# Rebalancing buffers and moving the second-half residual ahead of the embedding projection in the output-projection stage, with a different issue queue for the gated loads and a smaller DMA scratch

A Trainium2 kernel in Tile, reviewed for correctness before it was run.

## The reference

~~~python
import jax, jax.numpy as jnp
from jax import lax
import numpy as np
D_MODEL = 2048
BATCH = 1
SEQ = 512
DEPTH = 1
PLE_DIM = 256
MIX_WIDTH = D_MODEL
HG_KEY = 128
HG_VAL = 128
HG_WIDTH = MIX_WIDTH // 2
HG_HEADS = HG_WIDTH // HG_KEY
ATT_HEAD_DIM = 128
ATT_WIDTH = MIX_WIDTH - HG_WIDTH
ATT_HEADS = ATT_WIDTH // ATT_HEAD_DIM
DILATED_BRANCHES = ((128, 1), (512, 4), (2048, 16))
ATT_BLOCK = 128
CHUNK = 64
D_FF = 5632
CONV_WIDTH = 3
EPS = 1e-6
IN_SIZES = (HG_WIDTH, HG_WIDTH, HG_WIDTH, HG_WIDTH, ATT_WIDTH, ATT_WIDTH, ATT_WIDTH)
IN_COLS = sum(IN_SIZES)
kernel_name = 'hymba_style_hgrn2_dilated_attn_trunk'
def rms_norm(x, w):
    x32 = x.astype(jnp.float32)
    y = x32 * lax.rsqrt(jnp.mean(x32 * x32, axis=-1, keepdims=True) + EPS)
    return (y * w.astype(jnp.float32)).astype(x.dtype)
def hgrn2_mixer(q_raw, f_raw, i_raw, g_raw, lb, norm_w):
    B, S, _ = q_raw.shape
    f32 = jnp.float32
    q = jax.nn.silu(q_raw.astype(f32)).reshape(B, S, HG_HEADS, HG_KEY)
    lbh = lb.astype(f32).reshape(HG_HEADS, HG_KEY)
    f = lbh + (1.0 - lbh) * jax.nn.sigmoid(f_raw.astype(f32).reshape(B, S, HG_HEADS, HG_KEY))
    k = 1.0 - f
    logf = jnp.log(f)
    v = i_raw.astype(f32).reshape(B, S, HG_HEADS, HG_VAL)
    n_chunks = S // CHUNK
    def to_chunks(t):
        return t.reshape(B, n_chunks, CHUNK, HG_HEADS, t.shape[-1]).transpose(1, 0, 3, 2, 4)
    qc, kc, vc = to_chunks(q), to_chunks(k), to_chunks(v)
    bc = jnp.cumsum(to_chunks(logf), axis=3)
    causal = jnp.tril(jnp.ones((CHUNK, CHUNK), dtype=bool))
    def step(state, xs):
        qt, kt, vt, bt = xs
        inter = jnp.einsum('bhck,bhkv->bhcv', qt * jnp.exp(bt), state)
        rel = bt[:, :, :, None, :] - bt[:, :, None, :, :]
        decay = jnp.exp(jnp.where(causal[:, :, None], rel, -jnp.inf))
        scores = jnp.einsum('bhtk,bhsk,bhtsk->bhts', qt, kt, decay)
        intra = jnp.einsum('bhts,bhsv->bhtv', scores, vt)
        b_last = bt[:, :, -1, :]
        new_state = jnp.exp(b_last)[..., None] * state + jnp.einsum(
            'bhsk,bhsv->bhkv', kt * jnp.exp(b_last[:, :, None, :] - bt), vt)
        return new_state, inter + intra
    s0 = jnp.zeros((B, HG_HEADS, HG_KEY, HG_VAL), f32)
    _, oc = lax.scan(step, s0, (qc, kc, vc, bc))
    o = oc.transpose(1, 0, 3, 2, 4).reshape(B, S, HG_HEADS, HG_VAL)
    o = o * lax.rsqrt(jnp.mean(o * o, axis=-1, keepdims=True) + EPS)
    o = o.reshape(B, S, HG_WIDTH) * norm_w.astype(f32) * jax.nn.silu(g_raw.astype(f32))
    return o.astype(q_raw.dtype)
def dilated_branch(q, k, v, window, dilation):
    B, Sp, H, E = q.shape
    span = window // dilation
    nb = Sp // dilation // ATT_BLOCK
    def to_blocks(t):
        return t.reshape(B, nb, ATT_BLOCK, dilation, H, E).transpose(0, 3, 4, 1, 2, 5)
    def with_prev(t):
        prev = jnp.pad(t[:, :, :, :-1], ((0, 0), (0, 0), (0, 0), (1, 0), (0, 0), (0, 0)))
        return jnp.concatenate([prev, t], axis=4)
    qb = to_blocks(q)
    kw, vw = with_prev(to_blocks(k)), with_prev(to_blocks(v))
    s = jnp.einsum('brhnqe,brhnke->brhnqk', qb, kw) * (E ** -0.5)
    qi = jnp.arange(ATT_BLOCK)[:, None]
    kj = jnp.arange(2 * ATT_BLOCK)[None, :]
    dist = ATT_BLOCK + qi - kj
    blk = jnp.arange(nb)[:, None, None]
    valid = (dist >= 0) & (dist <= span) & ((blk > 0) | (kj >= ATT_BLOCK)[None])
    s = jnp.where(valid, s, -jnp.inf)
    lse = jax.nn.logsumexp(s, axis=-1)
    o = jnp.einsum('brhnqk,brhnke->brhnqe', jnp.exp(s - lse[..., None]), vw)
    o = o.transpose(0, 3, 4, 1, 2, 5).reshape(B, Sp, H, E)
    lse = lse.transpose(0, 3, 4, 1, 2).reshape(B, Sp, H)
    return o, lse
def dilated_attention_mixer(q_raw, k_raw, v_raw):
    B, S, _ = q_raw.shape
    unit = ATT_BLOCK * max(d for _, d in DILATED_BRANCHES)
    Sp = -(-S // unit) * unit
    def prep(t):
        t = t.astype(jnp.float32).reshape(B, S, ATT_HEADS, ATT_HEAD_DIM)
        return jnp.pad(t, ((0, 0), (0, Sp - S), (0, 0), (0, 0)))
    q, k, v = prep(q_raw), prep(k_raw), prep(v_raw)
    branches = [dilated_branch(q, k, v, w, d) for w, d in DILATED_BRANCHES]
    outs = jnp.stack([o for o, _ in branches])
    lses = jnp.stack([l for _, l in branches])
    wts = jax.nn.softmax(lses, axis=0)
    o = jnp.einsum('nbsh,nbshe->bshe', wts, outs)[:, :S]
    return o.reshape(B, S, ATT_WIDTH).astype(q_raw.dtype)
def conv_gated_mlp(u, w_up, conv_w, conv_b, w_down):
    S = u.shape[1]
    up = u @ w_up
    pad = jnp.pad(up, ((0, 0), (CONV_WIDTH - 1, 0), (0, 0)))
    up = conv_b + sum(pad[:, j:j + S] * conv_w[j] for j in range(CONV_WIDTH))
    gate, val = jnp.split(up, 2, axis=-1)
    return (jax.nn.gelu(gate, approximate=True) * val) @ w_down
def setup_inputs(seed: int = 0) -> dict:
    key = jax.random.key(seed)
    ks = jax.random.split(key, 20)
    f32 = jnp.float32
    def nrm(k, shape, scale):
        return jax.random.normal(k, shape, f32) * scale
    def gain(k, shape):
        return 1.0 + 0.05 * jax.random.normal(k, shape, f32)
    L = DEPTH
    return {
        'x': nrm(ks[0], (BATCH, SEQ, D_MODEL), 1.0),
        'p': nrm(ks[1], (DEPTH, BATCH, SEQ, PLE_DIM), 1.0),
        'ln_mix_pre': gain(ks[2], (L, D_MODEL)),
        'w_in': nrm(ks[3], (L, D_MODEL, IN_COLS), D_MODEL ** -0.5),
        'lb_logits': nrm(ks[4], (L, HG_WIDTH), 0.1),
        'hgrn_norm': gain(ks[5], (L, HG_WIDTH)),
        'w_out': nrm(ks[6], (L, MIX_WIDTH, D_MODEL), MIX_WIDTH ** -0.5),
        'ln_mix_post': gain(ks[7], (L, D_MODEL)),
        'ln_ffn_pre': gain(ks[8], (L, D_MODEL)),
        'w_up': nrm(ks[9], (L, D_MODEL, 2 * D_FF), D_MODEL ** -0.5),
        'conv_w': nrm(ks[10], (L, CONV_WIDTH, 2 * D_FF), CONV_WIDTH ** -0.5),
        'conv_b': nrm(ks[11], (L, 2 * D_FF), 0.02),
        'w_down': nrm(ks[12], (L, D_FF, D_MODEL), D_FF ** -0.5),
        'ln_ffn_post': gain(ks[13], (L, D_MODEL)),
        'w_pe': nrm(ks[14], (L, PLE_DIM, D_MODEL), PLE_DIM ** -0.5),
        'w_pg': nrm(ks[15], (L, D_MODEL, D_MODEL), D_MODEL ** -0.5),
    }
def reference(x, p, ln_mix_pre, w_in, lb_logits, hgrn_norm, w_out, ln_mix_post,
              ln_ffn_pre, w_up, conv_w, conv_b, w_down, ln_ffn_post, w_pe, w_pg):
    lb_all = jnp.cumsum(jax.nn.softmax(lb_logits.astype(jnp.float32), axis=0), axis=0)
    lb_all = lb_all - lb_all[0]
    split_at = [int(c) for c in np.cumsum(IN_SIZES)[:-1]]
    h = x
    for l in range(DEPTH):
        u = rms_norm(h, ln_mix_pre[l])
        hq, hf, hi, hg, aq, ak, av = jnp.split(u @ w_in[l], split_at, axis=-1)
        o_rec = hgrn2_mixer(hq, hf, hi, hg, lb_all[l], hgrn_norm[l])
        o_att = dilated_attention_mixer(aq, ak, av)
        mixed = jnp.concatenate([o_rec, o_att], axis=-1) @ w_out[l]
        h = h + rms_norm(mixed, ln_mix_post[l])
        y = conv_gated_mlp(rms_norm(h, ln_ffn_pre[l]), w_up[l], conv_w[l], conv_b[l], w_down[l])
        h = h + rms_norm(y, ln_ffn_post[l])
        h = h + (p[l] @ w_pe[l]) * jax.nn.sigmoid(h @ w_pg[l])
    return h
_drawn_inputs = setup_inputs
def setup_inputs(seed=0):
    import zlib
    import numpy as np
    out = dict(_drawn_inputs(seed))
    spreads = {}
    factors = {'conv_b': 3.571}
    for name, (base, spread) in spreads.items():
        noise = np.random.default_rng([zlib.crc32(name.encode()), seed]).standard_normal(out[name].shape)
        drawn = base * np.exp(spread * noise) if base else spread * noise
        out[name] = __import__('jax').numpy.asarray(drawn.astype(out[name].dtype))
    for name, factor in factors.items():
        out[name] = (out[name] * factor).astype(out[name].dtype)
    return out
~~~

## The kernel before

This version passed the check below.

Parts that the change does not touch are left out, as marked.

~~~python
from contextlib import ExitStack
import numpy as np
import concourse.bass as bass
import concourse.tile as tile
from concourse import mybir
from concourse.masks import make_identity
from concourse._compat import with_exitstack
F32 = mybir.dt.float32
F32R = mybir.dt.float32r
BF16 = mybir.dt.bfloat16
I32 = mybir.dt.int32
AF = mybir.ActivationFunctionType
ALU = mybir.AluOpType
PSUM = bass.MemoryType.PSUM
P = 128
S = 512
D = 2048
TT = S // P
KB = D // P
DFF = 5632
NFB = DFF // P
HG = 8
AH = 8
CH = 64
EPS = 1e-6
SCALE = P ** -0.5
F_MIN = 4e-18
# ... lines 28 to 47 left out
def trunk(ctx, tc, x, p, ln_mix_pre, w_in, lb_logits, hgrn_norm, w_out, ln_mix_post,
# ... lines 49 to 51 left out
    PRI_W = 4000
    PRI_E = 2000
    PACE_A = 18
    const = ctx.enter_context(tc.tile_pool(name="const", bufs=1))
    rawp = ctx.enter_context(tc.tile_pool(name="rawp", bufs=2))
    splitp = ctx.enter_context(tc.tile_pool(name="splitp", bufs=4))
    slots = ctx.enter_context(tc.tile_pool(name="slots", bufs=1))
    mix_dram = tc.dram_tile([HG + AH, P, S], F32, name="mix_dram")
    h_dram = tc.dram_tile([S, D], F32, name="h_dram")
    g_dram = tc.dram_tile([NFB, P, S], F32, name="g_dram")
    pe_dram = tc.dram_tile([S, D], F32, name="pe_dram")
    ident = const.tile([P, P], F32, name="ident")
    make_identity(nc, ident)
    neg_half = const.tile([P, TT], F32, name="neg_half")
    nc.gpsimd.memset(neg_half, -0.5)
    def power(dst, ss, n, count):
        nc.gpsimd.tensor_scalar(ss, ss, 1.0 / count, EPS, op0=ALU.mult, op1=ALU.add)
        nc.gpsimd.tensor_tensor(dst, ss, neg_half[:, :n], op=ALU.pow)
    def act_slot(tag, name, tokens=S):
        return slots.tile([P, D // tokens, 2, tokens], F32R, tag=tag, name=name)
    steps = []
    pace = [24]
    passed = [0]
    def step():
        try:
            next(steps[0])
        except StopIteration:
            steps.pop(0)
    def tick(products):
        passed[0] += products
        if passed[0] >= pace[0]:
            passed[0] = 0
            if steps:
                step()
    def drain():
        while steps:
            step()
    def staggered(a, b):
        for _ in a:
            yield
            next(b, None)
        yield
        yield from b
    loaded = {}
    def load_unit(w, r0, c0, nk, ncol, name):
        raw = rawp.tile([P, nk, ncol], F32, tag="raw", name=f"raw_{name}")
        nc.sync.dma_start(raw, w[r0 : r0 + nk * P, c0 : c0 + ncol].rearrange("(k p) n -> p k n", p=P))
        loaded[name] = raw
    def weight_unit(w, r0, c0, nk, ncol, name, pri=PRI_W):
# ... lines 101 to 104 left out
        for k0 in range(0, nk, step):
            hi = splitp.tile([P, step, ncol], F32R, tag="hi", name=f"hi_{name}_{k0}")
            lo = splitp.tile([P, step, ncol], F32R, tag="lo", name=f"lo_{name}_{k0}")
# ... lines 108 to 111 left out
    def project_cols(w, c0, nblk, act, pool, name, tok=slice(0, S), ps=None, pri=PRI_W):
        if ps is None:
            ps = [pool.tile([P, S], F32, tag="acc", name=f"ps_{name}_{b}") for b in range(nblk)]
        nk = 16 // nblk
        for u in range(KB // nk):
            for k0, kstep, hi, lo in weight_unit(w, u * nk * P, c0, nk, nblk * P, f"{name}_{u}", pri):
                for b in range(nblk):
                    cols = slice(b * P, (b + 1) * P)
                    for i in range(kstep):
                        kb = u * nk + k0 + i
                        ah, al = (a[:, tok] for a in act(kb))
                        o = ps[b][:, tok]
                        nc.tensor.matmul(o, hi[:, i, cols], ah, start=kb == 0, stop=False)
                        nc.tensor.matmul(o, hi[:, i, cols], al, start=False, stop=False)
                        nc.tensor.matmul(o, lo[:, i, cols], ah, start=False, stop=kb == KB - 1)
                tick(3 * kstep * nblk * (tok.stop - tok.start) // S)
        return ps
    def project_rows(w, r0, c0, nkb, act, toks, pool, name, tag="acc", unit=4, units=None, ps=None):
        if ps is None:
            ps = [pool.tile([P, S], F32, tag=tag, name=f"ps_{name}_{t}") for t in range(len(toks))]
        if act is not None:
            toks = [(act, c) for c in toks]
        for u in units or range(nkb // unit):
            for k0, kstep, hi, lo in weight_unit(w, r0 + u * unit * P, c0, unit, S, f"{name}_{u}"):
                for t, (view, cols) in enumerate(toks):
                    for i in range(kstep):
                        kb = u * unit + k0 + i
                        ah, al = view(kb)
                        nc.tensor.matmul(ps[t], ah[:, cols], hi[:, i, :], start=kb == 0, stop=False)
                        nc.tensor.matmul(ps[t], ah[:, cols], lo[:, i, :], start=False, stop=False)
                        nc.tensor.matmul(ps[t], al[:, cols], hi[:, i, :], start=False, stop=kb == nkb - 1)
                    tick(3 * kstep)
        return ps
# ... lines 145 to 151 left out
    C_Q, C_F, C_I, C_G = 0, 1024, 2048, 3072
    C_AQ, C_AK, C_AV = 4096, 5120, 6144
    uT = [act_slot(f"A{i}", f"uT{i}") for i in range(4)]
    acc = ctx.enter_context(tc.tile_pool(name="acc", bufs=4, space=PSUM))
    aux = ctx.enter_context(tc.tile_pool(name="aux", bufs=4, space=PSUM))
    cols_c = const.tile([P, 4 * 2 * NFB], F32, name="cols_c")
    conv_c = cols_c.rearrange("p (j c) -> p j c", j=4)
    lb_c = const.tile([P, HG], F32, name="lb_c")
    oml_c = const.tile([P, HG], F32, name="oml_c")
    norm_c = const.tile([P, HG], F32, name="norm_c")
    zeros = const.tile([P, S], BF16, name="zeros")
    nc.gpsimd.memset(zeros, 0.0)
    ones = const.tile([P, P], F32R, name="ones")
    nc.vector.tensor_scalar(ones, ident, 0.0, 1.0, op0=ALU.mult, op1=ALU.add)
    with tc.tile_pool(name="pre", bufs=2) as pre:
        ln_b = pre.tile([P, D], F32, bufs=1, name="ln_b")
        xts = []
        for t in range(TT):
            xt = pre.tile([P, D], F32, tag="xt", bufs=4, name=f"xt{t}")
            for c in range(0, D, D if t else S):
                w = D if t else S
                nc.sync.dma_start(xt[:, c : c + w], x[0, t * P : (t + 1) * P, c : c + w])
            xts.append(xt)
            if t == 0:
                for c in range(0, D, S):
                    nc.sync.dma_start(ln_b[:, c : c + S], ln_mix_pre[0:1, c : c + S].partition_broadcast(P))
            if t < 2:
                load_unit(w_in[0], t * S, C_I, 4, S, f"hi0_{t}")
        for t in range(TT):
            xs = pre.tile([P, D], F32, tag="xs", name=f"xs{t}")
            ss = pre.tile([P, 1], F32, tag="ss", name=f"ss{t}")
            rs = pre.tile([P, 1], F32, tag="rs", name=f"rs{t}")
            if t == 0:
                s4 = pre.tile([P, 4], F32, bufs=1, name="s4")
# ... lines 186 to 193 left out
            for g in range(ahead):
                gg = slice(g * S, (g + 1) * S)
                xl[g] = pre.tile([P, S], F32, tag="xl", bufs=6, name=f"xl{t}_{g}")
                nc.gpsimd.tensor_tensor(xl[g], xts[t][:, gg], ln_b[:, gg], op=ALU.mult)
            power(rs, ss, 1, D)
            for g in range(4):
# ... lines 200 to 206 left out
                ps = aux.tile([P, 4, P], F32, tag="aux", name=f"xtr{t}_{g}")
# ... lines 208 to 211 left out
        hrow = pre.tile([2 * HG, P], F32, bufs=1, name="hrow")
        nc.sync.dma_start(hrow[0:HG, :], lb_logits.rearrange("a (h k) -> (a h) k", k=P))
        nc.sync.dma_start(hrow[HG : 2 * HG, :], hgrn_norm.rearrange("a (h k) -> (a h) k", k=P))
        hps = aux.tile([P, S], F32, tag="aux", name="hps")
        nc.tensor.transpose(hps[:, : 2 * HG], hrow, ident[: 2 * HG, : 2 * HG])
        nc.vector.tensor_copy(norm_c, hps[:, HG : 2 * HG])
        lg = pre.tile([P, HG], F32, bufs=1, name="lg")
        nc.vector.tensor_copy(lg, hps[:, :HG])
        dl = pre.tile([P, HG], F32, bufs=1, name="dl")
        nc.vector.tensor_tensor(dl, lg, lg, op=ALU.subtract)
        nc.scalar.activation(dl, dl, AF.Exp)
        inv = pre.tile([P, HG], F32, bufs=1, name="inv")
# ... lines 224 to 227 left out
        crow = pre.tile([2 * NFB, 4, P], F32, bufs=1, name="crow")
        for j in range(3):
            nc.sync.dma_start(crow[:, j, :], conv_w[0, j, :].rearrange("(c k) -> c k", k=P))
        nc.sync.dma_start(crow[:, 3, :], conv_b[0, :].rearrange("(c k) -> c k", k=P))
        cps = aux.tile([P, 4, 2 * NFB], F32, tag="aux", name="cps")
        for j in range(4):
# ... lines 234 to 236 left out
    with tc.tile_pool(name="hg", bufs=2) as hg:
        reset = hg.tile([P, S], F32, bufs=1, name="reset")
        nc.gpsimd.memset(reset, 1.0)
        nc.gpsimd.memset(reset.rearrange("p (c k) -> p c k", k=CH)[:, :, 0:1], 0.0)
        lmask = hg.tile([P, c_level.shape[1]], I32, bufs=1, name="lmask")
        nc.sync.dma_start(lmask, c_level)
        def evac_v(grp):
            ps = project_rows(w_in[0], 0, C_I + grp * 512, KB, u_act, full, acc, f"hi{grp}")
            vs = []
            for t in range(TT):
                v = hg.tile([P, 4, P], F32, tag="v", bufs=8, name=f"hv{grp}_{t}")
                with tc.high_priority(PRI_E):
                    nc.scalar.copy(v.rearrange("p a b -> p (a b)"), ps[t])
                vs.append(v)
            return vs
        def evac_q(pr):
            ps = project_cols(w_in[0], C_Q + pr * 256, 2, u_act, acc, f"hq{pr}")
            res = []
            for j in range(2):
                q = hg.tile([P, S], F32, tag="q", bufs=3, name=f"q{pr}_{j}")
                with tc.high_priority(PRI_E):
                    sg = hg.tile([P, S], F32, tag="sg", bufs=3, name=f"qs{pr}_{j}")
                    nc.scalar.activation(sg, ps[j], AF.Sigmoid)
                    nc.vector.tensor_tensor(q, ps[j], sg, op=ALU.mult)
                res.append(q)
            return res
        def evac_g(pr):
            ps = project_cols(w_in[0], C_G + pr * 256, 2, u_act, acc, f"hg{pr}")
            res = []
            for j in range(2):
                hh = pr * 2 + j
                g = hg.tile([P, S], F32, tag="g", bufs=3, name=f"g{pr}_{j}")
                with tc.high_priority(PRI_E):
                    sg = hg.tile([P, S], F32, tag="sg", bufs=3, name=f"gs{pr}_{j}")
                    nc.scalar.activation(sg, ps[j], AF.Sigmoid)
                    nc.vector.scalar_tensor_tensor(g, ps[j], norm_c[:, hh : hh + 1], sg, op0=ALU.mult, op1=ALU.mult)
                res.append(g)
            return res
        def evac_f(pr):
            ps = project_cols(w_in[0], C_F + pr * 256, 2, u_act, acc, f"hf{pr}")
            res = []
            for j in range(2):
                hh = pr * 2 + j
                k = hg.tile([P, S], F32, tag="k", bufs=3, name=f"k{pr}_{j}")
                b = hg.tile([P, S], F32, tag="b", bufs=3, name=f"b{pr}_{j}")
                with tc.high_priority(PRI_E):
                    f = hg.tile([P, S], F32, tag="sg", bufs=3, name=f"fs{pr}_{j}")
# ... lines 284 to 288 left out
                    nc.vector.tensor_tensor_scan(b, reset, f, 0.0, op0=ALU.mult, op1=ALU.add)
                res.append((k, b))
            return res
        def mix(hh, q, k, b, g, vs):
# ... lines 293 to 295 left out
            qk = hg.tile([P, S], F32, tag="qk", bufs=1, name=f"{n}_qk")
            qkh = hg.tile([P, S], F32R, tag="qkh", bufs=1, name=f"{n}_qkh")
            qkl = hg.tile([P, S], F32R, tag="qkl", bufs=1, name=f"{n}_qkl")
            nc.gpsimd.tensor_tensor(qk, q, k, op=ALU.mult)
            nc.scalar.copy(qkh, qk)
            nc.gpsimd.tensor_tensor(qkl, qk, qkh.bitcast(F32), op=ALU.subtract)
            d = hg.tile([P, 2, S], F32, tag="d", bufs=1, name=f"{n}_d2")
            bv = b.rearrange("p (a e) -> p a e", e=4)
# ... lines 304 to 310 left out
            dps = aux.tile([P, TT, P], F32, tag="aux", name=f"{n}_dps")
            dpf = dps.rearrange("p a b -> p (a b)")
            nc.tensor.matmul(dpf, ones, qkh, start=True, stop=False)
            nc.tensor.matmul(dpf, ones, qkl, start=False, stop=True)
            sc = hg.tile([P, TT, P], F32, tag="sc", bufs=2, name=f"{n}_sc")
            nc.vector.tensor_tensor(sc, ident.unsqueeze(1).to_broadcast([P, TT, P]), dps, op=ALU.mult)
            sps = aux.tile([P, TT, P], F32, tag="aux", name=f"{n}_s2")
# ... lines 318 to 321 left out
            for h in RADIX4:
                nb, blk = S // (4 * h), 4 * h
                zk = hg.tile([P, S], F32, tag="zk", bufs=2, name=f"{n}_zk{h}")
                zq = hg.tile([P, nb, 6 * h], F32, tag="zq", bufs=2, name=f"{n}_zq{h}")
# ... lines 326 to 350 left out
                for t2 in range(0, TT, 2):
                    sps = aux.tile([P, 2, 6 * 32], F32, tag="aux", name=f"{n}_r{h}_{t2}")
# ... lines 353 to 367 left out
            e = hg.tile([P, 2, S], F32, tag="e", bufs=2, name=f"{n}_e")
            ec = hg.tile([P, S // CH], F32, tag="ec", name=f"{n}_ec")
# ... lines 370 to 380 left out
            xps = aux.tile([P, TT, CH], F32, tag="aux", name=f"{n}_x")
# ... lines 382 to 391 left out
            et = hg.tile([P, TT], F32, tag="et", name=f"{n}_et")
            nc.vector.tensor_tensor(et, ecv[:, :, 0], ecv[:, :, 1], op=ALU.mult)
            yield
            kps = aux.tile([P, 3, P], F32, tag="aux", name=f"{n}_k")
            for t in range(3):
                nc.tensor.transpose(kps[:, t, :], ke[:, full[t]], ident)
            kT = hg.tile([P, 3, P], F32, tag="kT", bufs=1, name=f"{n}_kT")
            nc.scalar.copy(kT, kps)
            yield
            vps = aux.tile([P, 3, P], F32, tag="aux", name=f"{n}_kv")
            for t in range(3):
                nc.tensor.matmul(vps[:, t, :], kT[:, t, :], vs[t][:, hl, :], start=True, stop=True)
            state = hg.tile([P, 3, P], F32, tag="state", bufs=2, name=f"{n}_state")
# ... lines 405 to 410 left out
            ops = aux.tile([P, TT, P], F32, tag="aux", name=f"{n}_o")
            nc.tensor.matmul(ops.rearrange("p a b -> p (a b)"), zeros[:, :P], zeros, start=True, stop=True)
            for t in range(TT):
                nc.tensor.matmul(
                    ops[:, t, :], sc[:, t, :], vs[t][:, hl, :], start=False, stop=t == 0, skip_group_check=True
                )
                if t:
                    nc.tensor.matmul(
                        ops[:, t, :], qe[:, full[t]], state[:, t - 1, :], start=False, stop=True, skip_group_check=True
                    )
            ss = hg.tile([P, TT], F32, tag="ss", name=f"{n}_ss")
            rs = hg.tile([P, TT], F32, tag="rs", name=f"{n}_rs")
            on = hg.tile([P, TT, P], F32, tag="on", bufs=2, name=f"{n}_on")
# ... lines 424 to 429 left out
            tps = aux.tile([P, TT, P], F32, tag="aux", name=f"{n}_t")
            for t in range(TT):
                nc.tensor.transpose(tps[:, t, :], on[:, t, :], ident)
            og = hg.tile([P, S], F32, tag="og", bufs=1, name=f"{n}_og")
            nc.vector.tensor_tensor(og, tps.rearrange("p a b -> p (a b)"), g, op=ALU.mult)
            nc.gpsimd.dma_start(mix_dram[hh], og)
        vs = None
        for pr in range(HG // 2):
# ... lines 438 to 440 left out
            fs = evac_f(pr)
            gs = evac_g(pr)
            drain()
            steps.append(
                staggered(*(mix(pr * 2 + j, qs[j], fs[j][0], fs[j][1], gs[j], vs) for j in range(2)))
            )
        pace[0] = 12
# ... lines 448 to 450 left out
    slots_b = ctx.enter_context(tc.tile_pool(name="slots_b", bufs=1))
    def b_slot(i, name, tokens=S):
        return slots_b.tile([P, D // tokens, 2, tokens], F32R, tag=f"B{i}", name=name)
    with tc.tile_pool(name="at", bufs=2) as at:
        dmask = at.tile([P, S], F32, bufs=1, name="dmask")
        nc.sync.dma_start(dmask, c_dist)
        def evac_plain(c0, nm, tag):
            ps = project_cols(w_in[0], c0, 2, u_act, acc, nm)
            res = []
            for j in range(2):
                r = at.tile([P, 2, S], F32R, tag=tag, bufs=3, name=f"{nm}_{j}")
                with tc.high_priority(PRI_E):
                    split_to(r[:, 0, :], r[:, 1, :], ps[j])
                res.append(r)
            return res
        def attend(heads, qs, ks, vs, direct):
            home = [("A2", slots), ("A3", slots)] if direct else [("B0", slots_b), ("B1", slots_b)]
            pTs = [
                pl.tile([P, 2, 13, P], F32R, tag=tag, name=f"a{h}_pT") for h, (tag, pl) in zip(heads, home)
            ]
            sms = {}
            def scores(t):
                w = (t + 1) * P
                for h, q, k in zip(heads, qs, ks):
                    n = f"a{h}"
                    sps = aux.tile([P, S], F32, tag="aux", name=f"{n}_s{t}")
                    o = sps[:, :w]
                    nc.tensor.matmul(o, q[:, 0, full[t]], k[:, 0, :w], start=True, stop=False)
                    nc.tensor.matmul(o, q[:, 0, full[t]], k[:, 1, :w], start=False, stop=False)
                    nc.tensor.matmul(o, q[:, 1, full[t]], k[:, 0, :w], start=False, stop=True)
                    sm = at.tile([P, S], F32, tag="sm", bufs=4, name=f"{n}_sm{t}")
                    st = at.tile([P, 4], F32, tag="st", bufs=8, name=f"{n}_st{t}")
# ... lines 483 to 493 left out
            def turn(t):
                for h, pT in zip(heads, pTs):
                    tps = aux.tile([P, TT, P], F32, tag="aux", name=f"a{h}_t{t}")
# ... lines 497 to 507 left out
            for h, pT in zip(heads, pTs):
                n = f"a{h}"
                ops = aux.tile([P, S], F32, tag="aux", name=f"{n}_o")
# ... lines 511 to 522 left out
                else:
                    og = at.tile([P, S], F32, tag="sm", bufs=4, name=f"{n}_og")
                    nc.scalar.copy(og, ops)
                    nc.gpsimd.dma_start(mix_dram[HG + h], og)
        def load_mix():
            for c in range(7):
                st = at.tile([P, 2, S], F32, tag="mst", bufs=2, name=f"mst{c}")
                nc.sync.dma_start(st, mix_dram[c * 2 : (c + 1) * 2].rearrange("h p t -> p h t"))
                r = slice((c % 4) * 2, (c % 4) * 2 + 2)
                for th in range(2):
# ... lines 533 to 535 left out
        for pr in range(AH // 2):
            if pr % 2 == 0:
                ps = av_first if pr == 0 else project_rows(w_in[0], 0, C_AV + 512, KB, u_act, full, acc, "av1")
                vs = []
                for t in range(TT):
                    v = at.tile([P, 2, S], F32R, tag="v", bufs=4, name=f"av{pr}_{t}")
                    with tc.high_priority(PRI_E):
                        split_to(v[:, 0, :], v[:, 1, :], ps[t])
                    vs.append(v)
            qs = evac_plain(C_AQ + pr * 256, f"aq{pr}", "q")
            ks = evac_plain(C_AK + pr * 256, f"ak{pr}", "k")
            drain()
            last = pr == AH // 2 - 1
            if last:
                mixT = [
                    [b_slot(i, f"mT0_{i}", 256) for i in range(2)],
                    [act_slot(f"A{i}", f"mT1_{i}", 256) for i in range(2)],
                ]
                load_mix()
            steps.append(attend([pr * 2, pr * 2 + 1], qs, ks, vs, last))
        m_toks = [(slot_view(mixT[t // 2], 8), half[t % 2]) for t in range(TT)]
        pace[0] = PACE_A
# ... lines 558 to 560 left out
        project_rows(w_out[0], 0, 0, KB, None, m_toks, acc, "wo0", units=range(3, 4), ps=ps_wo)
    H8 = KB // 2
    def split_pair(pool, src, ncol, name):
        hi = splitp.tile([P, H8, ncol], F32R, tag="hi", name=f"hi_{name}")
        lo = splitp.tile([P, H8, ncol], F32R, tag="lo", name=f"lo_{name}")
        nc.scalar.copy(hi, src)
        nc.vector.tensor_tensor(lo, src, hi.bitcast(F32), op=ALU.subtract)
        return hi, lo
    a4_pool = ExitStack()
    a4p = a4_pool.enter_context(tc.tile_pool(name="a4p", bufs=1))
    ua = {}
    with tc.tile_pool(name="wo", bufs=2) as wo:
        def row(src, n, name):
            r = wo.tile([P, S], F32, tag="ln", bufs=6, name=f"{name}{n}")
            nc.sync.dma_start(r, src[0:1, n * S : (n + 1) * S].partition_broadcast(P))
            return r
        lnp = [row(ln_mix_post, n, "lnp") for n in range(4)]
        y = [wo.tile([P, D], F32, tag="y", bufs=4, name=f"y{t}") for t in range(TT)]
        sq = [wo.tile([P, 8], F32, tag="sq", bufs=4, name=f"sq{t}") for t in range(TT)]
        st = [wo.tile([P, 4], F32, tag="st", bufs=4, name=f"st{t}") for t in range(TT)]
        cut = [slice(n * S, (n + 1) * S) for n in range(4)]
        k1, k2 = slice(0, D // 2), slice(D // 2, D)
        def evac(ps, ts, n):
            for p_, t in zip(ps, ts):
                with tc.high_priority(PRI_E):
                    junk = wo.tile([P, S], BF16, tag="junk", bufs=1, name=f"jk{t}_{n}")
                    nc.scalar.activation(junk, p_, AF.Square, accum_out=sq[t][:, n : n + 1])
                    nc.vector.tensor_tensor(y[t][:, cut[n]], p_, lnp[n], op=ALU.mult)
        def turn_half(src, dst, t, name):
            for c in range(2):
                ps = aux.tile([P, 4, P], F32, tag="aux", name=f"{name}{c}")
                for i in range(4):
                    nc.tensor.transpose(ps[:, i, :], src[:, (c * 4 + i) * P : (c * 4 + i + 1) * P], ident)
                r = slice(c * 4, c * 4 + 4)
                split_to(dst[:, r, 0, half[t % 2]], dst[:, r, 1, half[t % 2]], ps)
        def residual(ts):
            for t in ts:
                nc.vector.tensor_reduce(st[t][:, 0:1], sq[t][:, 0:4], axis=mybir.AxisListType.X, op=ALU.add)
                power(st[t][:, 1:2], st[t][:, 0:1], 1, D)
            for t in ts:
                for n in range(4):
                    xp = wo.tile([P, S], F32, tag="xp", bufs=2, name=f"xp{t}_{n}")
                    nc.scalar.dma_start(xp, x[0, t * P : (t + 1) * P, cut[n]])
                    nc.vector.scalar_tensor_tensor(
                        y[t][:, cut[n]], y[t][:, cut[n]], st[t][:, 1:2], xp, op0=ALU.mult, op1=ALU.add
                    )
                    junk = wo.tile([P, S], BF16, tag="junk", bufs=1, name=f"jh{t}_{n}")
                    nc.scalar.activation(junk, y[t][:, cut[n]], AF.Square, accum_out=sq[t][:, 4 + n : 5 + n])
                nc.scalar.dma_start(h_dram[t * P : (t + 1) * P, :], y[t])
                nc.vector.tensor_reduce(st[t][:, 2:3], sq[t][:, 4:8], axis=mybir.AxisListType.X, op=ALU.add)
                power(st[t][:, 3:4], st[t][:, 2:3], 1, D)
# ... lines 612 to 617 left out
        def first_half():
            yield from residual((0, 1))
            for t in (0, 1):
                scale(t, (0, 1))
                yield
                turn_half(y[t][:, k1], ua[1], t, f"u1t{t}")
                scale(t, (2, 3))
                yield
                turn_half(y[t][:, k2], ua[2], t, f"u2t{t}")
        def second_half():
            yield from residual((2, 3))
            for t in (2, 3):
                scale(t, (2, 3, 0, 1))
            for t in (2, 3):
                turn_half(y[t][:, k2], ua[3], t, f"u3t{t}")
                nc.vector.tensor_tensor(y[t - 2][:, k1], y[t - 2][:, k1], y[t][:, k1], op=ALU.subtract)
                nc.vector.tensor_tensor(y[t][:, k1], y[t][:, k2], y[t][:, k1], op=ALU.subtract)
                turn_half(y[t - 2][:, k1], ua[5], t, f"u5t{t}")
                nc.vector.scalar_tensor_tensor(
                    y[t][:, k2], y[t - 2][:, k1], -1.0, y[t][:, k2], op0=ALU.mult, op1=ALU.subtract
                )
                turn_half(y[t][:, k2], ua[6], t, f"u6t{t}")
                nc.vector.scalar_tensor_tensor(
                    y[t - 2][:, k2], y[t][:, k2], -1.0, y[t - 2][:, k2], op0=ALU.mult, op1=ALU.subtract
                )
                yield
            for t in (2, 3):
                turn_half(y[t][:, k1], ua[7], t, f"u7t{t}")
            for t in (2, 3):
                turn_half(y[t - 2][:, k2], ua[4], t, f"u4t{t}")
        whole = 2
        for n in range(whole):
            if n:
                ps_wo = project_rows(w_out[0], 0, n * S, KB, None, m_toks, acc, f"wo{n}")
            evac(ps_wo, range(TT), n)
        lnf = []
        for n in range(whole, 4):
            ps = project_rows(w_out[0], 0, n * S, KB, None, m_toks[:2], acc, f"wo{n}_0")
            evac(ps, (0, 1), n)
        ua[1], ua[2] = act_slot("A2", "ua1", 256), act_slot("A3", "ua2", 256)
        lnf = [row(ln_ffn_pre, n, "lnf") for n in range(4)]
        steps.append(first_half())
        step()
        pace[0] = 12
        for n in range(whole, 4):
            ps = project_rows(w_out[0], 0, n * S, KB, None, m_toks[2:], acc, f"wo{n}_1")
            evac(ps, (2, 3), n)
        drain()
        pace[0] = 24
        pT = act_slot("A1", "pT")
        for t in range(TT):
            pt = wo.tile([P, 256], F32, tag="pt", name=f"pt{t}")
            nc.sync.dma_start(pt, p[0, 0, t * P : (t + 1) * P, :])
            ps = aux.tile([P, 4, P], F32, tag="aux", name=f"ptr{t}")
            for i in range(2):
                nc.tensor.transpose(ps[:, i, :], pt[:, full[i]], ident)
            split_to(pT[:, 0:2, 0, full[t]], pT[:, 0:2, 1, full[t]], ps[:, 0:2, :])
        p_act = slot_view([pT], 4)
        for n in range(4):
            pe = project_rows(w_pe[0], 0, n * S, 2, p_act, full, acc, f"pe{n}", unit=2)
            for t in range(TT):
                with tc.high_priority(PRI_E):
                    pv = wo.tile([P, S], F32, tag="xp", bufs=2, name=f"pv{t}_{n}")
                    nc.scalar.copy(pv, pe[t])
                    nc.gpsimd.dma_start(pe_dram[t * P : (t + 1) * P, cut[n]], pv)
        ua[3], ua[5] = b_slot(0, "ua3", 256), b_slot(1, "ua5", 256)
        ua[6], ua[7] = act_slot("A0", "ua6", 256), act_slot("A1", "ua7", 256)
        ua[4] = a4p.tile([P, H8, 2, 256], F32R, name="ua4")
        steps.append(second_half())
        drain()
    with tc.tile_pool(name="ml", bufs=2) as ml:
        HT = 2 * P
        def load_group(j):
            raws = []
            for k in range(2):
                r = (ml if j % 2 else rawp).tile([P, H8, 2, P], F32, tag="raw", bufs=2, name=f"raw_u{j}_{k}")
                for i, c in enumerate((j * P, DFF + j * P)):
                    nc.sync.dma_start(
                        r[:, :, i, :],
                        w_up[0, k * H8 * P : (k + 1) * H8 * P, c : c + P].rearrange("(k p) n -> p k n", p=P),
                    )
                raws.append(r)
            return raws
        def operands(j):
            r1, r2 = load_group(j)
            w11, w12, w21, w22 = r1[:, :, 0, :], r1[:, :, 1, :], r2[:, :, 0, :], r2[:, :, 1, :]
            s5 = ml.tile([P, H8, P], F32, tag="s5", name=f"s5_{j}")
# ... lines 705 to 718 left out
        def product(o, ops, i, first):
            hi, lo = ops[i]
            for kb in range(H8):
                ah, al = ua[i][:, kb, 0, :], ua[i][:, kb, 1, :]
                nc.tensor.matmul(o, hi[:, kb, :], ah, start=first and kb == 0, stop=False, skip_group_check=True)
                nc.tensor.matmul(o, hi[:, kb, :], al, start=False, stop=False, skip_group_check=True)
                nc.tensor.matmul(o, lo[:, kb, :], ah, start=False, stop=kb == H8 - 1, skip_group_check=True)
        def partial(src, nm):
            r = ml.tile([P, HT], F32, tag=nm[:2], bufs=2, name=nm)
# ... lines 728 to 730 left out
        class Group:
            def __init__(self, j):
                self.j, self.ops = j, operands(j)
                self.cu = [ml.tile([P, S], F32, tag="cu", bufs=4, name=f"cu{j}_{i}") for i in range(2)]
                self.a = acc.tile([P, S], F32, tag="acc", name=f"psa_{j}")[:, :HT]
                self.b = aux.tile([P, S], F32, tag="aux", name=f"psb_{j}")[:, :HT]
# ... lines 737 to 742 left out
            def middle(self):
                j = self.j
                self.c = acc.tile([P, S], F32, tag="acc", name=f"psc_{j}")[:, :HT]
                product(self.a, self.ops, 6, False)
                u2 = partial(self.a, f"ub{j}")
                product(self.c, self.ops, 5, True)
                product(self.a, self.ops, 7, False)
                u3 = partial(self.a, f"uc{j}")
                with tc.high_priority(PRI_E):
                    nc.vector.tensor_tensor(self.cu[1][:, HT:], u3, self.c, op=ALU.add)
                self.u2 = u2
            def end(self):
                product(self.c, self.ops, 3, False)
                with tc.high_priority(PRI_E):
                    nc.vector.tensor_tensor(self.cu[0][:, HT:], self.u2, self.c, op=ALU.add)
                product(self.a, self.ops, 4, False)
                with tc.high_priority(PRI_E):
                    nc.scalar.copy(self.cu[1][:, :HT], self.a)
            def gate(self):
                j, t = self.j, []
                for i, c in enumerate((j, NFB + j)):
                    src = self.cu[i]
                    r = ml.tile([P, S], F32, tag="cv", bufs=5, name=f"cv{j}_{i}")
# ... lines 766 to 769 left out
                    if i == 0:
                        nc.scalar.activation(r, r, AF.Gelu_apprx_tanh)
                    t.append(r)
                nc.vector.scalar_tensor_tensor(t[1], t[1], -1.0, t[0], op0=ALU.mult, op1=ALU.mult)
                nc.gpsimd.dma_start(g_dram[j], t[1])
        nc.vector.tensor_scalar(conv_c[:, 3, NFB:], conv_c[:, 3, NFB:], -1.0, None, op0=ALU.mult)
        now = Group(0)
# ... lines 777 to 789 left out
    ytail = ctx.enter_context(tc.tile_pool(name="ytail", bufs=1))
    yacc = ytail.tile([P, TT, D], F32, name="yacc")
    with tc.tile_pool(name="fin", bufs=2) as fin:
        lno_b = fin.tile([P, D], F32, bufs=1, name="lno_b")
        nc.sync.dma_start(lno_b, ln_ffn_post[0:1, :].partition_broadcast(P))
        homes = {"A": act_slot, "B": lambda tag, name: b_slot(int(tag[1:]), name)}
        def load_gated(q, tag):
            gt = homes[tag[0]](tag, f"gT{q}")
            for c in range(2):
                gs = fin.tile([P, 2, S], F32, tag="gs", bufs=2, name=f"gs{q}_{c}")
                nc.sync.dma_start(gs, g_dram[q * 4 + c * 2 : q * 4 + c * 2 + 2].rearrange("b p t -> p b t"))
                r = slice(c * 2, c * 2 + 2)
                split_to(gt[:, r, 0, :], gt[:, r, 1, :], gs)
            return gt
        def accumulate(ps, t, n, part):
            nn = slice(n * 512, (n + 1) * 512)
            with tc.high_priority(PRI_E):
                if part == 0:
                    nc.scalar.copy(yacc[:, t, nn], ps)
                else:
                    nc.vector.tensor_tensor(yacc[:, t, nn], yacc[:, t, nn], ps, op=ALU.add)
        parts = (
            (range(0, 6), ("A2", "A3", "B0", "B1", "A1", "A0")),
            (range(6, 9), ("A2", "A3", "B0")),
            (range(9, 11), ("A1", "A0")),
        )
        def finish(t):
            st = fin.tile([P, 8], F32, tag="st", name=f"fst{t}")
            hps = []
            for n in range(4):
                nn = slice(n * 512, (n + 1) * 512)
                hp = fin.tile([P, S], F32, tag="hp", bufs=4, name=f"hp{t}_{n}")
                nc.sync.dma_start(hp, h_dram[t * P : (t + 1) * P, nn])
                hps.append(hp)
            for n in range(4):
                nn = slice(n * 512, (n + 1) * 512)
                junk = fin.tile([P, S], BF16, tag="junk", bufs=1, name=f"fj{t}_{n}")
# ... lines 827 to 830 left out
            for n in range(4):
# ... lines 832 to 834 left out
                nc.vector.scalar_tensor_tensor(yv, yv, st[:, 5:6], lno_b[:, nn], op0=ALU.mult, op1=ALU.mult)
                nc.gpsimd.tensor_tensor(yv, yv, hp, op=ALU.add)
                if n:
                    turn(t, n - 1)
                yield
            turn(t, 3)
        def turn(t, n):
            ps = aux.tile([P, 4, P], F32, tag="aux", name=f"h2t{t}_{n}")
# ... lines 843 to 859 left out
        h2T = [
            [act_slot("A2", "h2T0_0", 256), act_slot("A3", "h2T0_1", 256)],
            [b_slot(0, "h2T1_0", 256), b_slot(1, "h2T1_1", 256)],
        ]
        q0 = parts[2][0][0]
        for th in range(2):
            if th == 1:
                steps.extend([finish(0), finish(1)])
                pace[0] = 12
            for g in range(2):
# ... lines 870 to 879 left out
        def gate_out(pg, ts, n):
            nn = slice(n * S, (n + 1) * S)
            for p_, t in zip(pg, ts):
                pv = fin.tile([P, S], F32, tag="pv", bufs=3, name=f"pv{t}_{n}")
                nc.sync.dma_start(pv, pe_dram[t * P : (t + 1) * P, nn])
                with tc.high_priority(PRI_E):
                    sg = fin.tile([P, S], F32, tag="hp" if n else "sg", bufs=4 if n else 2, name=f"sg{t}_{n}")
                    nc.scalar.activation(sg, p_, AF.Sigmoid)
                    nc.vector.tensor_tensor(sg, sg, pv, op=ALU.mult)
                    nc.vector.tensor_tensor(sg, sg, yacc[:, t, nn], op=ALU.add)
                    (nc.sync if n == 3 else nc.gpsimd).dma_start(out[0, t * P : (t + 1) * P, nn], sg)
        for n in range(4):
            if n == 0:
                steps.extend([finish(2), finish(3)])
                pace[0] = 12
                pg = project_rows(w_pg[0], 0, 0, KB, None, h_toks[:2], acc, "pg0_0")
# ... lines 896 to 901 left out
                pg = project_rows(w_pg[0], 0, n * S, KB, None, h_toks, acc, f"pg{n}")
                gate_out(pg, range(TT), n)
_INS = [
    "x", "p", "ln_mix_pre", "w_in", "lb_logits", "hgrn_norm", "w_out", "ln_mix_post", "ln_ffn_pre",
    "w_up", "conv_w", "conv_b", "w_down", "ln_ffn_post", "w_pe", "w_pg",
]
def kernel(**inputs):
    import concourse.bacc as _bacc
    from concourse.bass_utils import run_bass_kernel_spmd as _run
    nc = _bacc.Bacc("TRN2", target_bir_lowering=False, num_devices=1, dynamic_dma_scratch_size=8192)
    arrays, args = {}, []
    consts = {"c_dist": dist_mask(), "c_level": level_masks()}
    for name in _INS + list(consts):
        a = np.ascontiguousarray(inputs[name] if name in inputs else consts[name])
        arrays[f"in_{name}"] = a
        args.append(nc.dram_tensor(f"in_{name}", a.shape, mybir.dt.from_np(a.dtype), kind="ExternalInput").ap())
    args.append(nc.dram_tensor("out_0", (1, S, D), F32, kind="ExternalOutput").ap())
    with tile.TileContext(nc) as tc:
        trunk(tc, *args)
# ... lines 921 to 923 left out
~~~

## The change

The change starts the residual and norm work for token tiles 2 and 3 as soon as the output projection is evacuated, so that it overlaps the small `w_pe` projection instead of following it. The residual input loads get a deeper buffer of their own, and the `pe` evacuation moves to a separate tag. The space comes from one fewer `ln` row, a single `pt` buffer and half of the software-DMA scratch. The gated activations are loaded through the GpSimd queue, which leaves the sync queue to the weights.

~~~diff
--- before.py
+++ after.py
@@ -570,9 +570,9 @@
     a4p = a4_pool.enter_context(tc.tile_pool(name="a4p", bufs=1))
     ua = {}
     with tc.tile_pool(name="wo", bufs=2) as wo:
         def row(src, n, name):
-            r = wo.tile([P, S], F32, tag="ln", bufs=6, name=f"{name}{n}")
+            r = wo.tile([P, S], F32, tag="ln", bufs=5, name=f"{name}{n}")
             nc.sync.dma_start(r, src[0:1, n * S : (n + 1) * S].partition_broadcast(P))
             return r
         lnp = [row(ln_mix_post, n, "lnp") for n in range(4)]
         y = [wo.tile([P, D], F32, tag="y", bufs=4, name=f"y{t}") for t in range(TT)]
@@ -598,9 +598,9 @@
                 nc.vector.tensor_reduce(st[t][:, 0:1], sq[t][:, 0:4], axis=mybir.AxisListType.X, op=ALU.add)
                 power(st[t][:, 1:2], st[t][:, 0:1], 1, D)
             for t in ts:
                 for n in range(4):
-                    xp = wo.tile([P, S], F32, tag="xp", bufs=2, name=f"xp{t}_{n}")
+                    xp = wo.tile([P, S], F32, tag="xp", bufs=4, name=f"xp{t}_{n}")
                     nc.scalar.dma_start(xp, x[0, t * P : (t + 1) * P, cut[n]])
                     nc.vector.scalar_tensor_tensor(
                         y[t][:, cut[n]], y[t][:, cut[n]], st[t][:, 1:2], xp, op0=ALU.mult, op1=ALU.add
                     )
@@ -663,11 +663,17 @@
             ps = project_rows(w_out[0], 0, n * S, KB, None, m_toks[2:], acc, f"wo{n}_1")
             evac(ps, (2, 3), n)
         drain()
         pace[0] = 24
+        ua[3], ua[5] = b_slot(0, "ua3", 256), b_slot(1, "ua5", 256)
+        ua[6] = act_slot("A0", "ua6", 256)
+        ua[4] = a4p.tile([P, H8, 2, 256], F32R, name="ua4")
+        late = second_half()
+        for _ in range(2):
+            next(late)
         pT = act_slot("A1", "pT")
         for t in range(TT):
-            pt = wo.tile([P, 256], F32, tag="pt", name=f"pt{t}")
+            pt = wo.tile([P, 256], F32, tag="pt", bufs=1, name=f"pt{t}")
             nc.sync.dma_start(pt, p[0, 0, t * P : (t + 1) * P, :])
             ps = aux.tile([P, 4, P], F32, tag="aux", name=f"ptr{t}")
             for i in range(2):
                 nc.tensor.transpose(ps[:, i, :], pt[:, full[i]], ident)
@@ -676,15 +682,13 @@
         for n in range(4):
             pe = project_rows(w_pe[0], 0, n * S, 2, p_act, full, acc, f"pe{n}", unit=2)
             for t in range(TT):
                 with tc.high_priority(PRI_E):
-                    pv = wo.tile([P, S], F32, tag="xp", bufs=2, name=f"pv{t}_{n}")
+                    pv = wo.tile([P, S], F32, tag="pv", bufs=2, name=f"pv{t}_{n}")
                     nc.scalar.copy(pv, pe[t])
                     nc.gpsimd.dma_start(pe_dram[t * P : (t + 1) * P, cut[n]], pv)
-        ua[3], ua[5] = b_slot(0, "ua3", 256), b_slot(1, "ua5", 256)
-        ua[6], ua[7] = act_slot("A0", "ua6", 256), act_slot("A1", "ua7", 256)
-        ua[4] = a4p.tile([P, H8, 2, 256], F32R, name="ua4")
-        steps.append(second_half())
+        ua[7] = act_slot("A1", "ua7", 256)
+        steps.append(late)
         drain()
     with tc.tile_pool(name="ml", bufs=2) as ml:
         HT = 2 * P
         def load_group(j):
@@ -796,9 +800,9 @@
         def load_gated(q, tag):
             gt = homes[tag[0]](tag, f"gT{q}")
             for c in range(2):
                 gs = fin.tile([P, 2, S], F32, tag="gs", bufs=2, name=f"gs{q}_{c}")
-                nc.sync.dma_start(gs, g_dram[q * 4 + c * 2 : q * 4 + c * 2 + 2].rearrange("b p t -> p b t"))
+                nc.gpsimd.dma_start(gs, g_dram[q * 4 + c * 2 : q * 4 + c * 2 + 2].rearrange("b p t -> p b t"))
                 r = slice(c * 2, c * 2 + 2)
                 split_to(gt[:, r, 0, :], gt[:, r, 1, :], gs)
             return gt
         def accumulate(ps, t, n, part):
@@ -907,9 +911,9 @@
 ]
 def kernel(**inputs):
     import concourse.bacc as _bacc
     from concourse.bass_utils import run_bass_kernel_spmd as _run
-    nc = _bacc.Bacc("TRN2", target_bir_lowering=False, num_devices=1, dynamic_dma_scratch_size=8192)
+    nc = _bacc.Bacc("TRN2", target_bir_lowering=False, num_devices=1, dynamic_dma_scratch_size=4096)
     arrays, args = {}, []
     consts = {"c_dist": dist_mask(), "c_level": level_masks()}
     for name in _INS + list(consts):
         a = np.ascontiguousarray(inputs[name] if name in inputs else consts[name])
~~~

## The check

The check is the build for the chip, then a run in the instruction-level simulator with its race detector on. The run must end, and the outputs must be finite and agree with the reference within bounds. The ways it can end:

A. it passes
B. a data race: two accesses to the same memory (SBUF, PSUM or DRAM) that nothing orders, a PSUM bank conflict among them
C. a semaphore race: a wait that different increments can meet, or an increment or clear that is not ordered with a wait and can change what the wait sees
D. deadlock or hang: instructions wait on each other for ever, whether the build finds the cycle, the simulator stops, or the run times out
E. NaN or inf turns up in an output or on the way
F. wrong values: finite, but they differ from the reference by more than the check allows
G. a read of memory that was never written or still holds another tile's data, or an access out of bounds
H. the build refuses the kernel: no space, an operand or instruction that the hardware rules do not allow, or a check of the builder such as low-precision accumulation
I. the chip stops the program with an error

## The review, before the run

**SBUF space (the tightest count).** Per partition, the `wo` pool changes as follows:
- `ln` 6→5 is −2 KiB.
- `xp` 2→4 is +4 KiB.
- The new `pv` tag with two buffers is +4 KiB.
- `pt` 2→1 is −1 KiB.

The net is +5120 B, and halving the scratch returns 4096 B, so at least 1024 B of old slack is needed.

The live pools, with small tiles rounded to 32 B, are:
- the visible constants at about 3584 B;
- `rawp` 16 KiB, `splitp` 32 KiB, A0–A3 64 KiB, B0–B1 32 KiB and `a4p` 16 KiB;
- `wo`, formerly 52480 B.

That gives 219904 B against 216 KiB = 221184 B before, and 225024 B against 220 KiB = 225280 B after. It fits with 256 B to spare. With 128 B rounding it would miss by 896 B. Undoing either saving (`ln` or `pt`) would also overflow, so the sizes look fitted to the limit. Other phases only gain room.

**`ln` with five slots (least trusted for ordering).** Eight tiles share five slots:
- `lnf0` takes the spare slot.
- `lnf1` and `lnf2` take those of `lnp0` and `lnp1`, whose last readers are already emitted.
- `lnf3` needs the slot of `lnp2`, which `evac(ps, (2, 3), n)` at n=2 still reads later in the code.

`scale(t, (2, 3))` of `first_half` needs `lnf3` and is emitted inside `wo2_1`, so a cycle has to be ruled out:
- The chain is `lnf3` load → release of `lnp2` → evacuation of tiles 2 and 3 → the `wo2_1` matmuls.
- Those matmuls need `mixT`, `raw`, `hi`/`lo` and `acc`, none of which `first_half` holds.
- `first_half` uses `aux`, `xp` and `y[0..1]`. The shared `junk` slot is used by `residual((0, 1))`, which needs no `lnf`.
- The blocked load delays the `u2` transposes, while ready weight loads and matmuls go on. There is no cycle, only lost overlap.

**Generator order.** `late = second_half()` is advanced twice, then appended and drained.
- `second_half` has its two loop yields besides those of `residual`, so two `next` calls cannot exhaust it.
- If both land in `residual((2, 3))`, only `y`, `sq`, `st`, `xp`, `junk` and `h_dram` are written.
- If `residual` yields only once, the second call reaches `turn_half` into `ua[3]`, `ua[5]` and `ua[6]`, all already assigned. `ua[7]` is used only after the loop and is set before `drain()`.
- `first_half` is drained earlier, so the updates to `y[t - 2]` follow its transposes.

**Slot reuse.**
- B0 and B1 held `mixT[0]`, last read in `wo3_0`.
- A0 held `mixT[1][0]`, last read in `wo3_1`, before `ua6`.
- A1 goes `mixT[1][1]` → `pT` → `ua7`, in that order as before.
- `a4p` is untouched until `u4`.

**`pt`, `pv`, `xp`.** A single `pt` serialises load, transpose and reload, and is safe. `pv` and `xp` no longer share a rotation, and each reader is emitted after its writer.

**`g_dram` on GpSimd.** The store `nc.gpsimd.dma_start(g_dram[j], t[1])` and the new load now use one issuing queue. The Trainium skill (DMA: Bandwidth & Descriptors) says that a shared queue does not order a write before a later read, so the completion wait is required. `g_dram` is a `dram_tile`, so its accesses are tracked and the wait is generated. `gs` with two buffers is still released by `split_to`.

**Descriptor scratch.** One gated load has 128 × 2 runs of 2 KiB, about 16 descriptors per engine plus the completion one. At 16 B each, 4096 B holds about 256 per ring. With two `gs` loads and a few stores in flight, it does not fill.

**Numerics and initialisation.** No arithmetic, dtype or index changes. Every half of `ua[1..7]` is still written, and PSUM flags and banks are unchanged.

Least trusted place: the 256 B SBUF margin, then the late release of `lnp2`.

Chances: A 0.79, B 0.03, C 0.01, D 0.06, E 0.01, F 0.02, G 0.01, H 0.06, I 0.01.

Forecast: A

## The result

The version passed the check. It also gave the right result on a Trainium2 chip.

## Which parts matter

Each of these was run through the same check:

- the change without its part at lines 574 to 574 (from `r = wo.tile([P, S], F32, tag="ln", bufs=6, name=f"{name}{n}")`) of the kernel before: was refused by the build ("ValueError: Not enough space for pool "wo" with 58.25 kb per partition, max_allocated=0 in MemoryType.SB. There was 56.34375 kb per partition left /   Pool allocated at kernel.py:572 /   line 924, in kernel: trunk(tc, *args)")
- the change without its part at lines 602 to 602 (from `xp = wo.tile([P, S], F32, tag="xp", bufs=2, name=f"xp{t}_{n}")`) of the kernel before: passed the check
- the change without its part at lines 680 to 686 (from `pv = wo.tile([P, S], F32, tag="xp", bufs=2, name=f"pv{t}_{n}")`) of the kernel before: was refused by the build ("AssertionError: In a pool, same tags must have the same bufs, align_bytes and offset, but bufs 2 != 4 or align_bytes 32 != 32 or offset None != None for xp /   line 926, in kernel: trunk(tc, *args) /   line 686, in trunk: pv = wo.tile([P, S], F32, tag="xp", bufs=2, name=f"pv{t}_{n}")")

## Why

**SBUF space.** This margin is small, and a run measures it. With `bufs=6` put back on the `ln` line, the build refused pool "wo": 58.25 kb wanted, 56.34375 kb left. One `ln` buffer is [128, 512] F32, which is 2 KiB per partition, so the version as changed wants 56.25 kb. It fits with 0.09375 kb, or 96 bytes, to spare.

The change adds 4 KiB for `xp` and 4 KiB for `pv`, and takes back 2 KiB from `ln` and 1 KiB from `pt`, a net 5 KiB. If `dynamic_dma_scratch_size=4096` returns 4 KiB per partition, the old layout had 1.09375 kb spare, and the halved scratch is also needed. Putting back `pt` with two buffers would want 57.25 kb. Neither of these two was run.

**The tag of `pv`.** `xp` in `residual` now has `bufs=4`. A `pv` left as `tag="xp", bufs=2` was refused by the build: "In a pool, same tags must have the same bufs". The new tag `pv` avoids this. That run stopped at the `pv` line, so it says nothing about the generator lines reverted with it.

**The deeper `xp`.** The version with `xp` back at two buffers passed, so the four buffers are not needed for correctness. Their effect on time is not shown.

**Five `ln` slots.** Four hold `lnp`, and `lnf0` takes the fifth. `lnf1` and `lnf2` reuse the slots of `lnp0` and `lnp1`, whose last readers stand earlier in the code.

`lnf3` stands before the `wo2_1` projection and reuses the slot of `lnp2`. The last reader of `lnp2` is `evac(ps, (2, 3), n)` at n=2, later in the code. The waiter therefore precedes the holder's release. With six slots, `lnf3` took the slot of `lnp1` and had no such wait.

Weight loads in `load_unit` and the `ln` rows both use `nc.sync`. A blocked `lnf3` fixed in that queue ahead of the `wo2_1` weights would close a cycle. The build found none: the tile receives its slot only at its first write, and other ready work may pass it. The residual part of `first_half` and the projection need nothing from `lnf`. No run isolates this point, because the six-slot version does not build.

**The generator advanced early.** `ua[3]`, `ua[5]`, `ua[6]` and `ua[4]` are assigned before `late = second_half()`. Two `next(late)` calls cannot pass both `yield`s in its loop, even if `residual` yielded nothing, so `ua[7]` is not reached before `ua[7] = act_slot("A1", "ua7", 256)`. Enough further `next` calls would reach `ua[7]` too early; not run. The `drain()` before it completes `first_half`, so its transposes of `y[0]` and `y[1]` come before `second_half` overwrites those tiles.

**Slot A1.** First writes come in the order `mixT[1][1]`, `pT`, `ua7`. The last reads of `pT` are the `pe` projections, which stand before `ua[7]` is written.

**`g_dram`.** The load in `load_gated` now uses the same queue as `nc.gpsimd.dma_start(g_dram[j], t[1])`. The Trainium skill (DMA: Bandwidth & Descriptors) says a shared queue does not order a read behind an earlier write. The dependency on the `dram_tile` must supply a completion wait. The race detector reported nothing.

**Not settled.** The smallest workable scratch, the exact point where `late` pauses (part of `residual` is left out) and any gain in speed.

## On a chip

A simulator pass leaves open whether a smaller descriptor scratch holds on the real Pool queue, since the Trainium skill (Debugging Trainium Hangs) lists too many descriptors for the SBUF carveout as a cause of hangs. For this version the chip run gave the right result; how near 4096 bytes comes to the limit rests on nothing shown.

## The review in hindsight

The forecast was right, and the space count held. The review's figure for pool `wo`, 52480 + 5120 = 57600 bytes, is exactly the 56.25 kb that the refused six-slot run implies. Its statement that undoing the `ln` saving would overflow was confirmed.

The total was slightly loose. It gave "256 B to spare", while the build's numbers give 96. What lies outside `wo`, or is held back from the pools, therefore takes 160 bytes more than the estimate, which rested on "the visible constants at about 3584 B".

The `lnf3` wait was found and placed correctly. The step "ready weight loads and matmuls go on" was thinner than it looks: the weights and the `ln` rows share `nc.sync`, and the review did not ask what keeps the blocked load from standing ahead of the weights there.

The generator check was sound. "`pv` and `xp` no longer share a rotation" did not note that keeping one tag with two different `bufs` would be refused.

## What to carry to other kernels

When a change deepens one buffer, add up every tag of the pool against what is left: here one 2 KiB buffer more was refused with 96 bytes of margin. When one use of a tag gets a new `bufs`, look for every other use of that tag in the pool, since the builder requires them equal. When a tag loses a slot, work out again which earlier tile each later one displaces, and whether that tile's last reader stands before or after it in the code.
